# A change to a kernel

A Trainium2 kernel in Tile. Each change is traced through the code before it is run; then its result is given, and at the end why.

## The inputs

From the reference program:

~~~python
D_MODEL = 1024
BATCH = 1
SEQ = 512
DEPTH = 2
GRID_W = 64
CTX_LEN = 256
EPS = 1e-6
HEAD_DIM = 64
D_MIX = D_MODEL
W_GROUP = D_MIX // 4
SSD_HEADS = W_GROUP // HEAD_DIM
SSD_GROUPS = 2
SSD_STATE = 64
SSD_CONV = 5
SSD_CHUNK = 128
SSD_XBC = W_GROUP + 2 * SSD_GROUPS * SSD_STATE
COLS_A = W_GROUP + SSD_XBC + 2 * SSD_HEADS
HY_CH = W_GROUP
HY_ORDER = 2
HY_SHORT = 3
HY_EMB = 33
HY_BANDS = (HY_EMB - 1) // 2
HY_FILT = 64
HY_TARGET = 1e-2
HY_FAST_PCT = 0.3
HY_SLOW_PCT = 1.5
HY_MAX_DECAY = math.log(HY_TARGET) / HY_FAST_PCT
HY_MIN_DECAY = math.log(HY_TARGET) / HY_SLOW_PCT
COLS_B = (HY_ORDER + 1) * HY_CH
ATT_HEADS = W_GROUP // HEAD_DIM
ATT_KV = 2
COLS_ATT = ATT_HEADS * HEAD_DIM + 2 * ATT_KV * HEAD_DIM
WINDOW = 128
BLOCK = 128
ROPE_THETA = 10000.0
OFF_B = COLS_A
OFF_C = OFF_B + COLS_B
OFF_D = OFF_C + COLS_ATT
D_IN = OFF_D + COLS_ATT
D_FF = 4 * D_MODEL
kernel_name = 'hybrid_parallel_groups_flow_block'
~~~

The reference program's inputs, by name, type and shape:

~~~text
x: float32 [1, 512, 1024]
c: float32 [1, 1024]
ctx: float32 [1, 256, 1024]
c_ctx: float32 [1024]
w_mod: float32 [2, 1024, 6144]
b_mod: float32 [2, 6144]
norm_mix_pre: float32 [2, 1024]
norm_mix_post: float32 [2, 1024]
norm_mlp_pre: float32 [2, 1024]
norm_mlp_post: float32 [2, 1024]
w_in: float32 [2, 1024, 2568]
w_out: float32 [2, 1024, 1024]
ssd_conv_w: float32 [2, 5, 512]
ssd_conv_b: float32 [2, 512]
ssd_a_log: float32 [2, 2, 4]
ssd_dt_bias: float32 [2, 2, 4]
ssd_d: float32 [2, 4]
ssd_norm: float32 [2, 256]
hy_conv_w: float32 [2, 3, 768]
hy_conv_b: float32 [2, 768]
hy_w1: float32 [2, 33, 64]
hy_b1: float32 [2, 64]
hy_freq1: float32 [2, 64]
hy_w2: float32 [2, 64, 64]
hy_b2: float32 [2, 64]
hy_freq2: float32 [2, 64]
hy_w3: float32 [2, 64, 1024]
hy_b3: float32 [2, 1024]
hy_bias: float32 [2, 2, 256]
attn_sink: float32 [2, 4]
q_norm: float32 [2, 64]
k_norm: float32 [2, 64]
mlp_w1: float32 [2, 1024, 4096]
mlp_w2: float32 [2, 4096, 1024]
~~~

## The kernel

This version passes the check below. Parts that the changes do not touch are left out, as marked.

~~~python
import itertools
import math
from contextlib import ExitStack
import numpy as np
import concourse.bass as bass
import concourse.tile as tile
from concourse import mybir
from concourse.masks import make_identity
from concourse._compat import with_exitstack
F32 = mybir.dt.float32
F32R = mybir.dt.float32r
BF16 = mybir.dt.bfloat16
I32 = mybir.dt.int32
AF = mybir.ActivationFunctionType
ALU = mybir.AluOpType
AX = mybir.AxisListType
ADD, SUB, MUL = ALU.add, ALU.subtract, ALU.mult
D = 1024
SEQ = 512
CTX = 256
NTOK = SEQ + CTX
NT = NTOK // 128
DEPTH = 2
HD = 64
EPS = 1e-6
D_FF = 4096
GRID_W = 64
ROPE_THETA = 10000.0
HY_EMB = 33
HY_BANDS = 16
HY_TARGET = 1e-2
HY_MAX_DECAY = math.log(HY_TARGET) / 0.3
HY_MIN_DECAY = math.log(HY_TARGET) / 1.5
OFF_B, OFF_C, OFF_D = 776, 1544, 2056
WU = 264
NEG = -1.0e30
P_CW, P_CB, P_HW, P_HB, P_HBIAS = 0, 20, 24, 42, 48
P_NMIX, P_NMLP, P_BM, P_SN, P_B3 = 52, 60, 68, 100, 102
P_N = 110
R_DTB, R_AL, R_DS, R_SK, R_QN, R_KN, R_N = 0, 8, 16, 20, 24, 88, 152
def hi12(v):
    v = np.ascontiguousarray(v, np.float32)
    u = v.view(np.uint32)
    u = (u + np.uint32(0x7FF) + ((u >> np.uint32(12)) & np.uint32(1))) & np.uint32(0xFFFFF000)
    return u.view(np.float32)
def hilo(v):
    h = hi12(np.asarray(v, np.float64).astype(np.float32))
    lo = hi12((np.asarray(v, np.float64) - h).astype(np.float32))
    return h, lo
def shape_constants():
    out = {}
    for n in (SEQ, CTX):
# ... lines 53 to 57 left out
        F = np.stack([np.cos(th) + sg * np.sin(th), np.cos(th) - sg * np.sin(th)])
# ... lines 59 to 94 left out
    col = np.tile(np.arange(GRID_W, dtype=f32), SEQ // GRID_W)
# ... lines 96 to 109 left out
def layout(inp):
    f = {k: np.ascontiguousarray(v) for k, v in inp.items()}
    L = DEPTH
# ... lines 113 to 121 left out
    def cols(v, n):
        return v.reshape(L, n, 128).transpose(0, 2, 1)
# ... lines 124 to 140 left out
MARKS = None
PRIO_W = 4000
PM = (3, 2, 1)
SF = (5, 6, 8, 8)
W0 = (3, 2)
ME = (4, 1, 2)
EN = (("dve",), ("act", "dve"), ("dve",))
W2 = (1, 1, 2, 1)
W_IN_UNITS = (("dq", [(2056, 256)]), ("dkv", [(2312, 256)]), ("cq", [(1544, 256)]), ("ckv", [(1800, 256)]),
              ("h0", [(776, 256)]), ("h1", [(1032, 256)]), ("h2", [(1288, 256)]),
              ("z", [(0, 256), (768, 8)]), ("x0", [(256, 256)]), ("x1", [(512, 256)]))
def chain(*gens):
    for g in gens:
        yield from g
def cut(x, c0, n):
    return x[0][:, c0:c0 + n] if c0 < SEQ else x[1][:, c0 - SEQ:c0 - SEQ + n]
class K:
    def __init__(self, tc, A, out, taps, ctx, nlayers=DEPTH):
        self.tc, self.nc, self.A, self.out, self.taps = tc, tc.nc, A, out, taps
        self.nl = nlayers
        P = lambda n, b, **kw: ctx.enter_context(tc.tile_pool(name=n, bufs=b, **kw))
        self.cst = P("cst", 1)
        self.lp = P("lp", 1)
        self.raw_p = P("raw", 3)
# ... lines 165 to 167 left out
        self.pad = self.sm_p.tile([128, 24], F32, tag="pad", name="pad", bufs=1)
        self.n = 0
        self.st = ""
        self.lab = "setup"
        self.slots = {}
    def weave(self, *gens):
        live = [[g, n, self.st, self.lab] for g, n in gens]
        while live:
            for e in list(live):
                self.st = e[2]
                self.mark(e[3])
                for _ in range(e[1]):
                    if next(e[0], self) is self:
                        live.remove(e)
                        break
                e[2], e[3] = self.st, self.lab
    def do(self, *gens):
        for g in gens:
            for _ in g:
                pass
    def mark(self, label):
        self.lab = label
        if MARKS is not None:
            MARKS.append((label, int(self.nc.get_next_instruction_name().split("-")[-1])))
    def nm(self, s):
        self.n += 1
        return f"{s}_{self.n}"
    def push(self, name, tags, side="left", psum=False):
        kw = dict(space=bass.MemoryType.PSUM) if psum else dict(side=side)
        pool = self.tc.alloc_tile_pool(name=self.nm(name), bufs=1, reuse_waits="tile", **kw)
        for tag, v in tags.items():
            assert tag not in self.slots, tag
            self.slots[tag] = (pool,) + v
        return pool, list(tags)
    def pop(self, h):
        h[0].release()
        for t in h[1]:
            del self.slots[t]
    def a(self, tag, shape=None, dt=None):
        pool, w, d, b = self.slots[tag]
        shape = [128] + list((shape,) if isinstance(shape, int) else shape or (w,))
        assert int(np.prod(shape[1:])) <= w, (tag, shape)
        return pool.tile(shape, dt or d, tag=tag, name=self.nm(tag), bufs=b)
    def t2(self, shape=(128, 512), dt=F32):
        return self.t2_p.tile(list(shape), dt, tag="t", name=self.nm("t"))
    def sm(self, n, dt=F32, tag="s", bufs=None):
        if n > 8:
            bufs = {"s": 4, "ry": 2}.get(tag, 1)
        return self.sm_p.tile([128, n], dt, tag=f"{self.st}{tag}{n}", name=self.nm("s"), bufs=bufs)
    def pg(self):
        return self.a("pg")
    def hi(self, dst, src, eng="act"):
        if eng == "act":
            self.nc.scalar.activation(dst, src, AF.Copy)
        else:
            self.nc.vector.tensor_copy(dst, src)
    def lo(self, dst, src, h):
        self.nc.vector.tensor_tensor(dst, src, h.bitcast(F32), SUB)
    def rsqrt(self, ms, n, w=0):
# ... lines 227 to 234 left out
        for _ in range(3):
# ... lines 236 to 242 left out
    def rms_r(self, ss, n, width):
        ms = self.sm(n, F32, "ms", 4)
        self.nc.vector.tensor_scalar(ms, ss, 1.0 / width, EPS, MUL, ADD)
        return self.rsqrt(ms, n)
    def mm3(self, out, ah, al, bh, bl, first, last):
        mm = self.nc.tensor.matmul
        mm(out, ah, bh, start=first, stop=False)
        mm(out, ah, bl, start=False, stop=False)
        mm(out, al, bh, start=False, stop=last)
    def tap(self, name, ap, where=None):
        if name in self.taps:
            o = self.taps[name]
            self.nc.sync.dma_start(o if where is None else o[where], ap)
    def plan(self):
        A, U = self.A, []
# ... lines 258 to 272 left out
        self.upos = {k: i for i, (k, _) in enumerate(U)}
        self.utiles = {}
        self.unext = 0
    def mlp_order(self):
        o = [("a", 0, 0), ("a", 0, 1)]
        for f in range(1, 8):
            o += [("a", f, 0), ("b", f - 1, 0), ("b", f - 1, 1), ("a", f, 1)]
        return o + [("b", 7, 0), ("b", 7, 1)]
    def load_units(self, upto, prio=PRIO_W):
        nc = self.nc
        with self.tc.high_priority(offset=prio):
            while self.unext <= min(upto, len(self.units) - 1):
                key, halves = self.units[self.unext]
                hs = []
                for pcs in halves:
                    nk = pcs[0].shape[0] // 128
                    wd = 512 if nk == 2 else 256 if len(pcs) == 1 else WU
                    raw = self.raw_p.tile([128, nk, wd], F32, tag="r", name=self.nm("r"))
                    if key[1] == "o" and key[2] < 2:
                        sp = self.a("wx", (2, nk, wd))
                    else:
                        sp = self.wsp_p.tile([128, 2, nk, wd], F32R, tag="w", name=self.nm("w"))
                    n = 0
                    for ap in pcs:
                        w = ap.shape[1]
                        nc.sync.dma_start(raw[:, :, n:n + w], ap.rearrange("(k p) n -> p k n", p=128))
                        n += w
                    self.hi(sp[:, 0, :, :n], raw[:, :, :n])
                    self.lo(sp[:, 1, :, :n], raw[:, :, :n], sp[:, 0, :, :n])
                    hs.append(sp)
                self.utiles[key] = hs
                self.unext += 1
    def unit(self, *key, ahead=1):
        self.load_units(self.upos[key] + ahead)
        hs = self.utiles[key]
        def w(part, k, c0, n):
            return hs[k // 4][:, part, k % 4, c0:c0 + n]
        return w
    def tform(self, w, c0, XT, block, m=128):
        p = self.pg()
        mm = self.nc.tensor.matmul
        b0, bn = block
        for k in range(8):
            Xh, Xl = cut(XT[0][k], b0, bn), cut(XT[1][k], b0, bn)
            self.mm3(p[:m, :bn], w(0, k, c0, m), w(1, k, c0, m), Xh, Xl, k == 0, k == 7)
        return p
    def nform(self, w, c0, n, XT, t, out):
        for k in range(8):
            xh, xl = cut(XT[0][k], 128 * t, 128), cut(XT[1][k], 128 * t, 128)
            self.mm3(out, xh, xl, w(0, k, c0, n), w(1, k, c0, n), k == 0, k == 7)
    def nform2(self, ws, X, t, out):
        ts = slice(128 * t, 128 * t + 128)
        for k in range(4):
            w = ws[k // 2][:, :, k % 2]
            self.mm3(out, X[k][0][:, ts], X[k][1][:, ts], w[:, 0], w[:, 1], k == 0, k == 3)
    def setup(self):
        nc, A = self.nc, self.A
        self.ident = self.cst.tile([128, 128], F32, name="ident")
        make_identity(nc, self.ident)
        self.identr = self.cst.tile([128, 128], F32R, name="identr")
        nc.vector.tensor_copy(self.identr, self.ident)
        self.cT = self.cst.tile([128, 8, 2], F32, name="cT")
        nc.sync.dma_start(self.cT.rearrange("p k c -> p (k c)"), A["cT"])
        th = self.sm(16)
        nc.scalar.activation(th, self.cT.rearrange("p k c -> p (k c)"), AF.Tanh, scale=0.5)
        ch = self.sm(16)
        nc.vector.tensor_scalar(ch, self.cT.rearrange("p k c -> p (k c)"), 0.5, None, MUL)
        self.in_mlp = False
        self.one = self.cst.tile([128, 1], F32, name="one")
        nc.gpsimd.memset(self.one, 1.0)
        self.scT = self.cst.tile([128, 8, 2], F32, name="scT")
        nc.vector.scalar_tensor_tensor(self.scT.rearrange("p k c -> p (k c)"), th, 1.0, ch, ADD, MUL)
        self.jn = self.cst.tile([128, 1024], BF16, name="jn")
        self.pp = []
        for l in range(self.nl):
            t = self.cst.tile([128, P_N], F32, name=f"pp{l}")
            nc.sync.dma_start(t, A["pp"][l])
            self.pp.append(t)
        self.tri = self.cst.tile([128, 5, 128], F32, name="tri")
        self.rope = self.cst.tile([128, 2, 4, 64], F32, name="rope")
        self.wmask = self.cst.tile([128, 384], F32R, name="wmask")
        self.rows = self.cst.tile([128, DEPTH, R_N], F32, name="rows")
        self.xd = self.tc.dram_tile([NTOK, D], F32, name="xd")
        self.us_d = [self.tc.dram_tile([6, 128, NTOK], F32, name=f"us{l}") for l in range(self.nl)]
        self.xb_d = [self.tc.dram_tile([4, 128, NTOK], F32, name=f"xb{l}") for l in range(self.nl)]
        self.sz_d = [self.tc.dram_tile([NTOK, 256], F32, name=f"sz{l}") for l in range(self.nl)]
        self.y_d = [self.tc.dram_tile([4, 128, NTOK], F32, name=f"yy{l}") for l in range(self.nl)]
        self.spec = {(l, n): self.tc.dram_tile([n // 128, 128, 1024], F32, name=f"spec{l}_{n}")
                     for l in range(self.nl) for n in ((SEQ, CTX) if l < DEPTH - 1 else (SEQ,))}
        self.mods = {}
        self.gates = {}
    def setup2(self):
        nc, A = self.nc, self.A
        nc.sync.dma_start(self.tri.rearrange("p a b -> p (a b)"), A["tri"])
        nc.sync.dma_start(self.rope.rearrange("p a b c -> p (a b c)"), A["rope"])
        nc.gpsimd.dma_start(self.wmask, A["wmask"])
        for l in range(self.nl):
            nc.sync.dma_start(self.rows[:, l, :], A["rows"][l:l + 1].to_broadcast([128, R_N]))
    def mod_section(self, l, s):
        self.mark("mod_section")
        nc = self.nc
        self.st = "m"
        p = self.a("pmod" if "pmod" in self.slots else "pn" if "pn" in self.slots else "pg")
        for k in range(8):
            raw = self.a("wm") if "wm" in self.slots else self.raw_p.tile([128, 1024], F32, tag="r", name=self.nm("r"))
            nc.sync.dma_start(raw, self.A["w_mod"][l, 128 * k:128 * k + 128, 1024 * s:1024 * s + 1024])
            for q in range(4):
                nc.tensor.matmul(p[32 * q:32 * q + 2, 0:256], self.scT[:, k, :],
                                 raw[:, 256 * q:256 * q + 256], start=k == 0, stop=k == 7)
            yield
        ms = []
        for hf in range(2):
            m = self.t2()
            for q in range(2):
                r = 32 * (2 * hf + q)
                nc.scalar.activation(m[0:2, 256 * q:256 * q + 256], p[r:r + 2, 0:256], AF.Copy)
            ms.append(m)
        return ms
    def mod_sums(self, l, s, hf):
        nc = self.nc
        acc = self.a("x", (2, 512))
        for kp in range(4):
            self.mark("mod_section")
            raw = self.raw_p.tile([128, 2, 512], F32, tag="r", name=self.nm("r"))
            c0 = 1024 * s + 512 * hf
            nc.sync.dma_start(raw, self.A["w_mod"][l, 256 * kp:256 * kp + 256, c0:c0 + 512].rearrange("(k p) n -> p k n", p=128))
            for k in range(2):
                for c in range(2):
# ... lines 401 to 403 left out
                    else:
                        nc.vector.scalar_tensor_tensor(acc[:, c], raw[:, k], sc, acc[:, c], MUL, ADD)
            yield
        self.mark("mod_section")
        return acc
    def mod_rows(self, acc):
        nc = self.nc
        p = self.a("pn")
        for r in range(4):
            nc.tensor.matmul(p[32 * r:32 * r + 1, 0:256], self.one, acc[:, r // 2, 256 * (r % 2):256 * (r % 2) + 256],
                             start=True, stop=True)
        ms = [self.t2() for _ in range(2)]
        for r in range(4):
            nc.scalar.activation(ms[r // 2][0:1, 256 * (r % 2):256 * (r % 2) + 256], p[32 * r:32 * r + 1, 0:256], AF.Copy)
        return ms
    def mod_cols(self, l, s, idx, gain=None):
        nc = self.nc
        if self.in_mlp:
            ms = []
            for hf in range(2):
                ms.append(self.mod_rows((yield from self.mod_sums(l, s, hf))))
            p = self.a("pn")
            for k in range(8):
# ... lines 427 to 429 left out
        else:
            ms = yield from self.mod_section(l, s)
            p = self.a("pmod" if "pmod" in self.slots else "pn" if "pn" in self.slots else "pg")
            for k in range(8):
                c = 128 * (k % 4)
                nc.tensor.transpose(p[:, 2 * k:2 * k + 2], ms[k // 4][0:2, c:c + 128], self.ident[:2, :2])
        o = self.lp.tile([128, 8, 2], F32, tag=f"mod{idx}", name=self.nm("mod"), bufs=2)
# ... lines 437 to 439 left out
        if gain is not None:
            gn = self.pp[l][:, gain:gain + 8]
            nc.vector.scalar_tensor_tensor(o, o, 1.0, gn.unsqueeze(2).to_broadcast([128, 8, 2]), ADD, MUL)
        self.mods[l, idx] = o
        yield
    def mod_gate_rows(self, l, s, post, hf, ms, d):
        nc = self.nc
        c = 512 * hf
        for src in (self.A["b_mod"][l:l + 1, 1024 * s + c:1024 * s + c + 512], self.A[post][l:l + 1, c:c + 512]):
            rr = self.t2()
            nc.sync.dma_start(rr[0:2], src.to_broadcast([2, 512]))
            for m, pr, _ in ms:
                nc.vector.tensor_tensor(m[pr], m[pr], rr[pr], ADD if src.name == self.A["b_mod"].name else MUL)
        for m, pr, rows in ms:
            nc.gpsimd.dma_start(d[rows if isinstance(rows, slice) else slice(rows, rows + 1), c:c + 512], m[pr])
# ... lines 455 to 468 left out
    def mod_list(self, l):
        return [self.mod_gate(l, 2, "norm_mix_post"), self.mod_cols(l, 3, 2), self.mod_cols(l, 4, 3, P_NMLP),
                self.mod_gate(l, 5, "norm_mlp_post")]
    def mod_first(self, l):
        return [self.mod_cols(l, 0, 0), self.mod_cols(l, 1, 1, P_NMIX)]
    def gate(self, l, s, which):
        t = self.a("gt")
        self.nc.sync.dma_start(t, self.gates[l, s][which:which + 1].to_broadcast([128, 1024]))
        return t
    def pre_norm(self, xs, xrs):
        nc = self.nc
        self.st = "r"
        ss = self.sm(len(xs))
        for i, x in enumerate(xs):
            nc.scalar.activation(self.jn if xrs[i] is x else xrs[i], x, AF.Square, accum_out=ss[:, i:i + 1])
        r = self.rms_r(ss, len(xs), D)
        for i, x in enumerate(xs):
            nc.scalar.activation(xrs[i], x, AF.Copy, scale=r[:, i:i + 1])
    def new_xt(self, halves=(0, 1), need=True):
        return [[(self.a(f"xl{h}"), self.a(f"xc{h}") if need else None) for h in halves for _ in range(4)] for _ in range(2)]
    def push_xt(self, halves=(0, 1), need=True):
        tags = {}
        for h in halves:
            tags[f"xl{h}"] = (SEQ, F32R, 8)
            if need:
                tags[f"xc{h}"] = (CTX, F32R, 8)
        return self.push("xt", tags)
# ... lines 496 to 517 left out
        self.st = "f"
# ... lines 519 to 531 left out
    def filter_head(self):
        self.mark("filters")
        nc = self.nc
        self.st = "f"
# ... lines 536 to 538 left out
        for i in range(2):
            dst = self.a("fh")
            for n, o in seqs:
# ... lines 542 to 544 left out
                MAGIC = 12582912.0
# ... lines 546 to 551 left out
    def filter_tables(self, n):
        big = n == SEQ
        ts = []
        for i in range(4 if big else 1):
            t = self.a("ft")
            self.nc.gpsimd.dma_start(t, self.A["ker%d" % n][i])
            ts.append(t.rearrange("p (a b k) -> p a b k", a=2, b=2) if big else
                      t.rearrange("p (a b c k) -> p a b c k", a=2, b=2, c=2))
        return ts
    def filter_seq(self, l, n, tabs, v=""):
        self.mark("filter_seq")
        nc, A = self.nc, self.A
        self.st = "f"
        big = n == SEQ
# ... lines 566 to 570 left out
        for o in range(2):
# ... lines 572 to 595 left out
            for cs in range(2):
                X = [self.a("fx" + v, (nb, 256)) for _ in range(2)]
# ... lines 598 to 631 left out
    def conv(self, acc, ps, n, w, b, taps):
        nc = self.nc
        r = taps // 2
        u = self.t2()
        nc.scalar.activation(u[:, :n], ps[:, :n], AF.Copy)
        nc.scalar.activation(acc[:, :n], ps[:, :n], AF.Identity, scale=w[:, r:r + 1], bias=b)
        for j in range(taps):
            s = j - r
            if s == 0:
                continue
            t0, t1 = max(0, -s), n - max(0, s)
            nc.vector.scalar_tensor_tensor(acc[:, t0:t1], u[:, t0 + s:t1 + s], w[:, j:j + 1], acc[:, t0:t1], MUL, ADD)
    def hyena_in(self, l, XT):
# ... lines 645 to 647 left out
        for q in range(3):
            w = self.unit(l, f"h{q}")
            for c in range(2):
                m = 2 * q + c
                for o, n in blocks:
                    p = self.tform(w, 128 * c, XT, (o, n))
                    acc = self.t2()
                    self.conv(acc, p, n, self.pp[l][:, P_HW + 3 * m:P_HW + 3 * m + 3],
                              self.pp[l][:, P_HB + m:P_HB + m + 1], 3)
                    self.nc.gpsimd.dma_start(self.us_d[l][m][:, o:o + n], acc[:, :n])
    def hyena(self, l, n, off, YT):
        self.mark("hyena")
        nc, A = self.nc, self.A
        big = n == SEQ
        h = n // 2
        nk = n // 128
        nt = h // 128
        v = "" if big else "c"
        def tmp(shape):
            return self.a("hf", shape) if big else self.t2((128,) + shape)
        def bank(tag):
            return self.a(tag if big else "pc")
        z = [self.a("hz" + v)[:, :n] for _ in range(2)]
        for c in range(2):
            nc.sync.dma_start(z[c], self.us_d[l][c][:, off:off + n])
        for o in range(2):
            ft = {}
            def ftab(sg, tcx, hl, kc):
                i = kc if big else 0
                if i not in ft:
                    ft[i] = self.a("ht")
                    nc.gpsimd.dma_start(ft[i], A["fwd%d" % n][i])
                if big:
                    c0 = 512 * sg + 256 * tcx + 128 * hl
                else:
                    c0 = 512 * sg + 256 * hl + 128 * kc
                return ft[i][:, c0:c0 + 128]
            pq = []
            for c in range(2):
# ... lines 687 to 689 left out
                nc.vector.tensor_tensor(t[:, 1], z[c][:, 0:h], rev, SUB)
                pq.append(t)
            X = []
            for sg in range(2 if big else 1):
                p = bank("ph3")
                for b in range(4):
                    c = b % 2
                    src = pq[c][:, sg, 128 * (b // 2):128 * (b // 2) + 128] if big else pq[c][:, b // 2, :]
                    nc.tensor.transpose(p[:, 128 * b:128 * b + 128], src, self.ident)
                x = self.a("hx" + v, (2, 512))
                self.hi(x[:, 0], p)
                self.lo(x[:, 1], p, x[:, 0])
                X.append(x)
                yield
            def xs(sg, tcx, hl):
                c0 = 256 * (tcx if big else sg)
                return X[sg if big else 0][:, hl, c0:c0 + 256]
            uv = []
            for kc in range(nk):
                kt = tmp((2, 256))
                nc.sync.dma_start(kt, self.spec[l, n][kc].rearrange("p (s o c) -> p s o c", s=2, o=2)[:, :, o, :])
                p = bank("ph2")
                for sg in range(2):
                    for tcx in range(nt):
                        self.mm3(p[:, 256 * sg:256 * sg + 256], ftab(sg, tcx, 0, kc), ftab(sg, tcx, 1, kc),
                                 xs(sg, tcx, 0), xs(sg, tcx, 1), tcx == 0, tcx == nt - 1)
                pv = p.rearrange("p (s c) -> p s c", s=2)
                a, b = tmp((2, 256)), tmp((2, 256))
                nc.vector.tensor_tensor(a, pv, kt[:, 0:1, :].to_broadcast([128, 2, 256]), MUL)
                nc.vector.tensor_tensor(b, pv, kt[:, 1:2, :].to_broadcast([128, 2, 256]), MUL)
                nc.vector.tensor_tensor(a[:, 0], a[:, 0], b[:, 1], SUB)
                nc.vector.tensor_tensor(a[:, 1], a[:, 1], b[:, 0], ADD)
                u = self.a("hu" + v, (2, 512))
                af = a.rearrange("p s c -> p (s c)")
                self.hi(u[:, 0], af)
                self.lo(u[:, 1], af, u[:, 0])
                uv.append(u)
                yield
            if big:
                ps = [bank("ph3") for _ in range(2)]
            else:
                p = bank("pc")
                ps = [p[:, 0:n], p[:, n:2 * n]]
            for kc in range(nk):
                tb = self.a("ht")
                nc.gpsimd.dma_start(tb, A["inv%d" % n][kc])
                tb = tb.rearrange("p (a b t) -> p a b t", a=2, b=2)
                for c in range(2):
                    for sg in range(2):
                        cc = 256 * sg + 128 * c
                        po = ps[c][:, 256 * sg:256 * sg + 256] if big else ps[c]
                        self.mm3(po, uv[kc][:, 0, cc:cc + 128], uv[kc][:, 1, cc:cc + 128], tb[:, sg, 0, :], tb[:, sg, 1, :],
                                 kc == 0 and sg == 0 and (big or c == 0), kc == nk - 1 and sg == 1 and (big or c == 1))
                yield
            for c in range(2):
                gate = tmp((n,))
                nc.sync.dma_start(gate, self.us_d[l][2 + 2 * o + c][:, off:off + n])
                yv = tmp((n,))
                p = ps[c]
                if big:
                    dd = tmp((256,))
                    nc.scalar.activation(dd, p[:, 256:512], AF.Copy)
                    nc.vector.tensor_tensor(yv[:, 0:h], p[:, 0:256], dd, ADD)
                    nc.vector.tensor_tensor(yv[:, n - 1:h - 1:-1], p[:, 0:256], dd, SUB)
                    src = yv
                else:
                    src = p
                bias = self.pp[l][:, P_HBIAS + 2 * o + c:P_HBIAS + 2 * o + c + 1]
                nc.vector.scalar_tensor_tensor(yv, z[c], bias, src, MUL, ADD)
                if o == 0:
                    nc.vector.tensor_tensor(z[c], yv, gate, MUL)
                else:
                    nc.vector.tensor_tensor(yv, yv, gate, MUL)
                    yh = cut(YT[0][2 + c], off, n)
                    self.hi(yh, yv, "dve")
                    self.lo(cut(YT[1][2 + c], off, n), yv, yh)
                yield
    def ssd_in(self, l, XT):
        self.mark("ssd_in")
        nc = self.nc
        self.st = "g"
        need = l < DEPTH - 1
        lat, cx = (0, SEQ), (SEQ, CTX)
        pp = self.pp[l]
        w = self.unit(l, "z")
        dtr = self.lp.tile([128, NT, 8], F32, tag="dtr", name=self.nm("dtr"))
        for t in range(NT):
            p = self.pg()
            if t < 4 or need:
                self.nform(w, 0, 264, XT, t, p[:, :264])
                th, s = self.t2((128, 256)), self.t2((128, 256))
                nc.scalar.activation(th, p[:, 0:256], AF.Tanh, scale=0.5)
                nc.vector.scalar_tensor_tensor(s, th, 1.0, p[:, 0:256], ADD, MUL)
                nc.gpsimd.dma_start(self.sz_d[l][128 * t:128 * t + 128], s)
                nc.scalar.activation(dtr[:, t, :], p[:, 256:264], AF.Copy)
            else:
                if t == 4:
                    pd = self.tform(w, 256, XT, cx, 8)
                    dtT = self.t2((128, CTX))[:8]
                    nc.scalar.activation(dtT, pd[:8, :CTX], AF.Copy)
                nc.tensor.transpose(p[:, 0:8], dtT[:, 128 * (t - 4):128 * (t - 3)], self.ident[:8, :8])
                nc.scalar.activation(dtr[:, t, :], p[:, 0:8], AF.Copy)
        self.ssd_pre(l, dtr)
        self.mark("ssd_in")
        self.st = "g"
        wh = self.sm(24)
        nc.vector.tensor_scalar(wh, pp[:, P_CW:P_CW + 24], 0.5, None, MUL)
        for q in range(2):
            w = self.unit(l, f"x{q}")
            for c in range(2):
                m = 2 * q + c
                blocks = [lat, cx] if (need or m < 3) else [lat]
                for o0, nn in blocks:
                    p = self.tform(w, 128 * c, XT, (o0, nn))
                    acc, th = self.t2()[:, :nn], self.t2()[:, :nn]
                    self.conv(acc, p, nn, wh[:, 5 * m:5 * m + 5], wh[:, 20 + m:21 + m], 5)
                    nc.scalar.activation(th, acc, AF.Tanh)
                    nc.vector.scalar_tensor_tensor(acc, th, 1.0, acc, ADD, MUL)
                    nc.gpsimd.dma_start(self.xb_d[l][m][:, o0:o0 + nn], acc)
    def ssd_pre(self, l, dtr):
        self.mark("ssd")
        nc = self.nc
        self.st = "s"
        rows = self.rows[:, l, :]
        N8 = NT * 8
        L = lambda tag, shape: self.lp.tile(shape, F32, tag=tag, name=self.nm(tag))
        f2 = lambda a: a.rearrange("p t e -> p (t e)")
        v = L("sv", [128, NT, 8])
        nc.vector.tensor_tensor(v, dtr, rows[:, R_DTB:R_DTB + 8].unsqueeze(1).to_broadcast([128, NT, 8]), ADD)
        e, s, s2, q = (self.sm(N8) for _ in range(4))
        nc.vector.scalar_tensor_tensor(e, f2(v), -1.0, f2(v), MUL, ALU.max)
# ... lines 821 to 829 left out
        nc.vector.scalar_tensor_tensor(q, q, 2.0, s, MUL, MUL)
        dt = L("sdt", [128, NT, 8])
        nc.vector.scalar_tensor_tensor(f2(dt), f2(v), 0.0, q, ALU.max, ADD)
        ea = self.sm(8)
        nc.scalar.activation(ea, rows[:, R_AL:R_AL + 8], AF.Exp)
        da = L("sda", [128, NT, 8])
        nc.vector.scalar_tensor_tensor(da, dt, -1.0, ea.unsqueeze(1).to_broadcast([128, NT, 8]), MUL, MUL)
        p = self.a("pm")
        for i in range(5):
            nc.tensor.matmul(p[:, N8 * i:N8 * i + N8], self.tri[:, i, :], f2(da), start=True, stop=True)
        E = L("sE", [128, 5, NT, 8])
        nc.scalar.activation(E.rearrange("p a t e -> p (a t e)"), p[:, :5 * N8], AF.Exp)
        wd = L("swd", [128, NT, 8])
        nc.vector.tensor_tensor(wd[:, :, 0:4], dt[:, :, 0:4], E[:, 3, :, 0:4], MUL)
        nc.vector.tensor_tensor(wd[:, :, 4:8], dt[:, :, 4:8], E[:, 2, :, 4:8], MUL)
        eo = L("seo", [128, NT, 8])
        nc.vector.tensor_copy(eo[:, :, 0:4], E[:, 0, :, 0:4])
        nc.vector.tensor_copy(eo[:, :, 4:8], E[:, 1, :, 4:8])
        tot = L("stot", [128, NT, 2, 2])
        for gi in range(2):
            nc.vector.tensor_copy(tot[64 * gi:64 * gi + 64],
                                  E[64 * gi:64 * gi + 64, 4].rearrange("p t (d h) -> p t d h", d=2)[:, :, :, 2 * gi:2 * gi + 2])
        self.sp = dt, da, wd, eo, tot
    def ssd(self, l, YT):
        self.mark("ssd")
        nc = self.nc
        self.st = "s"
        need = l < DEPTH - 1
# ... lines 858 to 868 left out
        st = [self.a("st", (NT, 128)) for _ in range(2)]
# ... lines 870 to 889 left out
        before = {}
        for d, order in ((0, (4, 5, 0, 1, 2, 3)), (1, (5, 4, 3, 2, 1, 0))):
# ... lines 892 to 901 left out
        for seq in (((0, 4),) if not need else ((0, 4), (4, 2))):
            t0, cnt = seq
            ss = self.lp.tile([128, 4], F32, tag="sss", name=self.nm("sss"))
# ... lines 905 to 971 left out
    def strict(self, d):
        return self.tri[:, 3, :] if d == 0 else self.tri[:, 2, :]
    def qkv_in(self, l, br, XT, pre=()):
        self.mark("qkv_in")
        nc = self.nc
        need = l < DEPTH - 1
        qk = [self.a("qk", (2, 384)) for _ in range(3)]
        V = [self.a("V", (NT, 128)) for _ in range(2)]
        w = {}
        def part(nm, ts):
            if nm not in w:
                w[nm] = self.unit(l, br + nm, ahead=0 if pre else 1)
# ... lines 984 to 1004 left out
    def qk_prep(self, l, br, qk):
        self.mark("qk_prep")
        nc = self.nc
        self.st = "p"
        need = l < DEPTH - 1
        rows = self.rows[:, l, :]
        h0s = {t: (0 if (t < 4 or need) else 4) for t in range(NT)}
        if br == "d":
            ss = self.lp.tile([128, NT, 6], F32, tag="dss", name=self.nm("dss"))
# ... lines 1014 to 1019 left out
            r = self.lp.tile([128, NT, 6], F32, tag="drr", name=self.nm("drr"))
# ... lines 1021 to 1048 left out
    def qk_split(self, l, kv, qk):
        self.mark("qk_split")
        nc = self.nc
        need = l < DEPTH - 1
        QS = [self.a("QK") for _ in range(2)]
        KS = [self.a("QK") for _ in range(2)]
        for pair in range(3):
            SQ, SK = [], []
# ... lines 1057 to 1083 left out
    def attention(self, l, br, qk, V):
        ops = [self.qk_split(l, kv, qk) for kv in range(2)]
        for kv, (QS, KS) in enumerate(ops):
            self.attend(l, br, kv, QS, KS, V[kv], False)
            if l < DEPTH - 1:
                self.attend(l, br, kv, QS, KS, V[kv], True)
    def attend(self, l, br, kv, QS, KS, V, ctx_part):
        self.mark("attend")
        nc = self.nc
        self.st = "a"
# ... lines 1094 to 1098 left out
        yt = self.a("yt")
        for hh in range(2):
            h = 2 * kv + hh
            po = self.a("po")
            for pr in range(len(qts) // 2):
                pair = qts[2 * pr:2 * pr + 2]
                Ps = {}
                for t in pair:
# ... lines 1107 to 1132 left out
                    P = self.a("P")
# ... lines 1134 to 1168 left out
        nc.gpsimd.dma_start(self.y_d[l][(0 if win else 2) + kv][:, q0:q0 + nq], yt[:, :nq])
    def gated_norm(self, src, dst, gate):
        nc = self.nc
        self.st = "n"
        ss = self.sm(len(src))
        for i, y in enumerate(src):
            nc.scalar.activation(self.jn if dst[i] is y else dst[i], y, AF.Square, accum_out=ss[:, i:i + 1])
        r = self.rms_r(ss, len(src), D)
        for i, y in enumerate(src):
            nc.vector.scalar_tensor_tensor(dst[i], y, r[:, i:i + 1], gate, MUL, MUL)
    def residual(self, ts, ys, xsrc, last):
        nc = self.nc
        xs = []
        for t, y in zip(ts, ys):
            x = self.a("x")
            nc.sync.dma_start(x, xsrc(t))
            nc.vector.tensor_tensor(x, x, y, ADD)
            nc.gpsimd.dma_start((self.out if last else self.xd)[128 * t:128 * t + 128], x)
            xs.append(x)
        if not last:
            self.pre_norm(xs, ys)
    def x_in(self, l, t):
        if l == 0:
            return self.A["x"][128 * t:128 * t + 128] if t < 4 else self.A["ctx"][128 * t - 512:128 * t - 384]
        return self.xd[128 * t:128 * t + 128]
    QKV_TAGS = {"qk": (768, F32, 5), "V": (768, F32R, 4)}
    def run(self):
# ... lines 1196 to 1202 left out
        pp = self.push("pp", {"pf1": (512, F32, 2), "pf2": (512, F32, 2), "pf3": (512, F32, 1),
                              "pmod": (512, F32, 1), "pg": (512, F32, 2)}, psum=True)
        fl = self.push("filL", {"kd0": (512, F32, 8), "ko0": (512, F32, 4), "fk0": (512, F32, 2), "fx0": (1024, F32R, 4), "wm": (1024, F32, 6)})
        self.filter_loads()
        tb = self.filter_tables(SEQ)
        self.filter_head()
        def pre(pair):
            self.mark("pre")
            x2 = self.wsp_p.tile([128, 2, 4 * WU], F32, tag="w", name=self.nm("w"))
            xr2 = [x2[:, i, 0:1024] for i in range(2)]
            for i in range(2):
                nc.sync.dma_start(xr2[i], self.x_in(0, 2 * pair + i))
            self.pre_norm(xr2, xr2)
            return xr2
        xr = [pre(0)]
        self.weave((chain(self.mod_cols(0, 0, 0), self.mod_cols(0, 1, 1, P_NMIX)), W0[0]),
                   (self.filter_seq(0, SEQ, tb, "0"), W0[1]))
        self.pop(fl)
        XTp = self.push_xt()
        fa = self.push("qkv", self.QKV_TAGS)
        XT = self.new_xt()
        xr += [pre(1), pre(2)]
        for pair in range(3):
            self.mark("pre")
            self.pre_pair(xr[pair], pair, XT, self.mods[0, 1], self.mods[0, 0], EN[0])
        self.load_units(1, 0)
        if self.nl > 1:
            self.do(self.filter_seq(1, SEQ, tb))
        self.do(self.filter_seq(0, CTX, self.filter_tables(CTX)))
        self.setup2()
        self.qkv = self.qkv_in(0, "d", XT)
        self.pop(pp)
        self.pop(pf)
        for l in range(self.nl):
            XT, XTp, fa = self.layer(l, XT, XTp, fa)
    def layer(self, l, XT, XTp, fa):
        nc = self.nc
        need = l < DEPTH - 1
        nt = NT if need else 4
        n = 128 * nt
        more = l + 1 < self.nl
        ra = self.push("attR", {"P": (768, F32, 4), "tA": (512, F32, 1), "tP": (384, F32, 2), "yt": (512, F32, 1),
                                "QK": (768, F32R, 8), "pt": (1024, F32R, 2), "sqk": (256, F32R, 4)}, "right")
        pp = self.push("ppA", {"ps": (1024, F32, PM[2]), "po": (512, F32, 1), "pm": (512, F32, PM[0]), "pg": (512, F32, PM[1])}, psum=True)
        for br in "dc":
            if br == "c":
                self.qkv = self.qkv_in(l, br, XT)
            qk, V = self.qkv
            self.qk_prep(l, br, qk)
            self.attention(l, br, qk, V)
        self.hyena_in(l, XT)
        self.ssd_in(l, XT)
        self.pop(ra)
        self.pop(fa)
        self.pop(XTp)
        self.pop(pp)
        yp = self.push_xt((0,), need)
        sd = self.push("ssd", {"sb": (768, F32, 1), "sc": (2 * n, F32, 1), "sx": (768, F32, 3), "st": (768, F32, 2),
                               "sf": (512, F32, SF[0] if need else SF[2]), "sy": (256, F32, 3 if need else 6), "sz": (256, F32, 4)}, "right")
        hyt = {"hz": (512, F32, 2), "hf": (512, F32, SF[1] if need else SF[3]), "ht": (1024, F32R, 3 if need else 6), "hx": (1024, F32R, 2),
               "hu": (1024, F32R, 4)}
        if need:
            hyt.update({"hzc": (256, F32, 2), "hxc": (1024, F32R, 1), "huc": (1024, F32R, 2)})
        hy = self.push("hy", hyt, "right")
        pp = self.push("ppB", {"ps": (512, F32, 1), "psd": (512, F32, 2), "ph2": (512, F32, 1 if need else 2),
                               "ph3": (512, F32, 2), "pc": (512, F32, 1), "pg": (512, F32, 1)}, psum=True)
        YT = self.new_xt((0,), need)
        self.load_units(self.upos[l, "o", 3])
        hys = [(self.hyena(l, SEQ, 0, YT), W2[0])]
        mods = self.mod_list(l)[0 if l == 0 else ME[0]:3 if l == 0 and more else 9]
        if need:
            hys.append((self.hyena(l, CTX, SEQ, YT), W2[3]))
        if l + 1 < self.nl:
            mods += self.mod_first(l + 1)[:ME[1]]
        self.weave(*hys, (self.ssd(l, YT), W2[1]), (chain(*mods), W2[2]))
        self.pop(pp)
        self.pop(hy)
        self.pop(sd)
        yb = self.push_xt((1,), need)
        fin = self.push("fin", {"ya": (1024, F32, nt), "x": (1024, F32, 2), "gt": (1024, F32, 2 if need else 1),
                                "tn": (256, F32, 2)}, "right")
        wx = self.push("wx", {"wx": (2048, F32R, 4)}, "right")
        pn = self.push("ppN", {"pn": (512, F32, 2)}, psum=True)
        pp = self.push("ppC", {"py": (1024, F32, 3)}, psum=True)
        self.mark("ysplit")
        yb4 = self.new_xt((1,), need)
        YT = [YT[i] + yb4[i] for i in range(2)]
        for c in range(4):
            for o, nn in ((0, SEQ), (SEQ, CTX)) if need else ((0, SEQ),):
                y_ = self.t2()[:, :nn]
                nc.sync.dma_start(y_, self.y_d[l][c][:, o:o + nn])
                yh = cut(YT[0][4 + c], o, nn)
                self.hi(yh, y_, "dve")
                self.lo(cut(YT[1][4 + c], o, nn), y_, yh)
        for i in range(2):
            for c in range(8):
                for o, nn in ((0, SEQ), (SEQ, CTX)) if need else ((0, SEQ),):
                    self.tap(f"yt{l}_{i}", cut(YT[i][c], o, nn).bitcast(F32), (slice(128 * c, 128 * c + 128), slice(o, o + nn)))
        ys = [self.a("ya") for _ in range(nt)]
        def place(lc, pairs):
            new = [[self.a(f"x{lc}{h}") for h in range(2) for _ in range(4)] for _ in range(2)]
            for i in range(2):
                XT2[i][:] = [(x, None) for x in new[i]] if lc == "l" else [(x[0], y) for x, y in zip(XT2[i], new[i])]
            return [lambda t=t: self.pre_pair(ys[t:t + 2], t // 2, XT2, self.mods[l, 3], self.mods[l, 2], EN[1]) for t in pairs]
        XT2, todo = [[], []], []
        for t in range(0, nt, 2):
            self.w_out(l, YT, ys, t)
            self.residual((t, t + 1), ys[t:t + 2], lambda i: self.x_in(l, i), False)
            if t == 2:
                todo = place("l", (0, 2))
                if need:
                    for f in todo:
                        f()
        if need:
            todo = place("c", (4,))
        else:
            todo.pop(0)()
        self.pop(pp)
        self.pop(wx)
        hp = self.push("H", {"H": (n, F32R, 12)}, "right")
        pp = self.push("ppM", {"pg": (512, F32, 6)}, psum=True)
        r = self.mlp(l, XT2, (yb, yp), nt, more, todo[0])
        self.pop(hp)
        self.pop(fin)
        if more:
            fa = self.push("qkv", self.QKV_TAGS)
            self.qkv = self.qkv_in(l + 1, "d", r[0], r[2])
        self.pop(pp)
        self.pop(pn)
        return r[0], r[1], fa
    def w_out(self, l, YT, ys, t0):
        self.mark("w_out")
        order = (2, 3, 1, 0)
        if t0 == 0:
            for kp in order:
                self.unit(l, "o", kp, ahead=0)
        if t0 in (0, 4):
            self.gt = self.gate(l, 2, t0 // 4)
        py = []
        for t in (t0, t0 + 1):
            p = self.a("py")
            for q in range(2):
                for kp in order:
                    for k in range(2):
                        w = self.utiles[l, "o", kp][q][:, :, k]
                        yh, yl = (cut(YT[i][2 * kp + k], 128 * t, 128) for i in range(2))
                        self.mm3(p[:, 512 * q:512 * q + 512], yh, yl, w[:, 0], w[:, 1],
                                 kp == order[0] and k == 0, kp == order[-1] and k == 1)
            py.append(p)
            self.tap(f"y{l}", p, slice(128 * t, 128 * t + 128))
        self.gated_norm(py, ys[t0:t0 + 2], self.gt)
    def mlp(self, l, XT, XTp, nt, more, rest):
        nc = self.nc
        blocks = [(0, 512), (512, 256)] if nt == NT else [(0, 512)]
        H = {}
        def heads(f, ws):
            hs = [(w, c, self.a("H"), self.a("H")) for w in ws for c in range(2)]
            H.setdefault(f, []).extend(x[2:] for x in hs)
            return hs
        def up(hs, blocks):
            self.mark("mlp1")
            for o, nn in blocks:
                for w, c, hh, hl in hs:
                    p = self.tform(w, 128 * c, XT, (o, nn))
                    r = self.t2()[:, :nn]
                    nc.scalar.activation(r, p[:, :nn], AF.Relu)
                    nc.scalar.activation(hh[:, o:o + nn], r, AF.Square)
                    nc.vector.tensor_tensor(r, r, r, MUL)
                    self.lo(hl[:, o:o + nn], r, hh[:, o:o + nn])
        hs = heads(0, [self.unit(l, "a", 0, q, ahead=0) for q in range(2)])
        b0 = blocks if nt == NT else [(0, 256), (256, 256)]
        up(hs, b0[:1])
        rest()
        up(hs, b0[1:])
        ya = [self.a("ya") for _ in range(nt)]
        mods = iter(())
        if more:
            mods = chain(*(self.mod_list(l)[3:] if l == 0 else ()), *self.mod_first(l + 1)[ME[1]:], *self.mod_list(l + 1)[:ME[0]])
        self.in_mlp = True
        for ab, f, q in self.mlp_order()[2:-2]:
            w = self.unit(l, ab, f, q)
            for _ in itertools.islice(mods, ME[2]):
                pass
            if ab == "a":
                up(heads(f, [w]), blocks)
            else:
                self.mark("mlp2")
                for t in range(nt):
                    p = self.pg()
                    self.nform2(self.utiles[l, ab, f, q], H[f], t, p)
                    dst = ya[t][:, 512 * q:512 * q + 512]
                    if f == 0:
                        nc.scalar.activation(dst, p, AF.Copy)
                    else:
                        nc.vector.tensor_tensor(dst, p, dst, ADD)
        for _ in mods:
            pass
        self.in_mlp = False
        self.mark("mlp2")
        for h in XTp:
            self.pop(h)
# ... lines 1404 to 1406 left out
        if more:
            XTp = self.push_xt()
            XTn = self.new_xt()
        if not more:
            self.finish(l, ya, H[7], nt)
            return XTn, XTp, pre
        for t0 in range(0, nt, 2):
            if t0 in (0, 4):
                gt = self.gate(l, 5, t0 // 4)
            for q in range(2):
                for t in (t0, t0 + 1):
                    p = self.pg()
                    self.nform2(self.utiles[l, "b", 7, q], H[7], t, p)
                    dst = ya[t][:, 512 * q:512 * q + 512]
                    nc.vector.tensor_tensor(dst, p, dst, ADD)
            y2 = ya[t0:t0 + 2]
            self.gated_norm(y2, y2, gt)
            self.residual((t0, t0 + 1), y2, lambda i: self.xd[128 * i:128 * i + 128], not more)
            if more:
                pre.append(lambda y2=y2, t0=t0: self.pre_pair(y2, t0 // 2, XTn, self.mods[l + 1, 1], self.mods[l + 1, 0], EN[2]))
        return XTn, XTp, pre
    def finish(self, l, ya, H, nt):
        nc = self.nc
        self.st = "n"
        gts = [self.gate(l, 5, i) for i in range(1 + (nt > 4))]
        for t in range(nt):
            x = self.a("x")
            nc.sync.dma_start(x, self.xd[128 * t:128 * t + 128])
            hv = [slice(512 * q, 512 * q + 512) for q in range(2)]
            ms, yg = [], []
            for q in range(2):
                p = self.pg()
                self.nform2(self.utiles[l, "b", 7, q], H, t, p)
                y = ya[t][:, hv[q]]
# ... lines 1441 to 1456 left out
@with_exitstack
def build(ctx, tc, A, out, taps=None, nlayers=DEPTH):
    K(tc, A, out, taps or {}, ctx, nlayers).run()
def kernel(**inputs):
    import concourse.bacc as bacc
    from concourse.bass_utils import run_bass_kernel_spmd
    a = layout({k: np.asarray(v) for k, v in inputs.items()})
    nc = bacc.Bacc("TRN2", target_bir_lowering=False, num_devices=1)
    A = {k: nc.dram_tensor(f"in_{k}_dram", v.shape, mybir.dt.from_np(v.dtype), kind="ExternalInput").ap()
         for k, v in a.items()}
    out = nc.dram_tensor("out_0_dram", (SEQ, D), F32, kind="ExternalOutput").ap()
    with tile.TileContext(nc) as tc:
        build(tc, A, out)
    r = run_bass_kernel_spmd(nc, [{f"in_{k}_dram": v for k, v in a.items()}], core_ids=[0])
    return r.results[0]["out_0_dram"].reshape(1, SEQ, D)
~~~

## The check

Each version is built for the chip and then run in the instruction-level simulator with its race detector on. The run must end, and the outputs must be finite and agree with the reference within bounds. A version can fail by a data race, a semaphore race, a deadlock, NaN or inf, wrong values, a read of memory that it has not written, or a refusal by the build. The simulator fills memory that was never written with NaN and refuses most reads of bytes that still belong to an earlier tile. Tile gives a tile its slot at its first write; tiles of one tag take their slots in the order in which the code first writes them, while other ready work may be reordered; a deadlock over slots is found when the kernel is built.

## Change 1, to the kernel above

~~~diff
--- before.py
+++ after.py
@@ -357,6 +357,7 @@
         self.xb_d = [self.tc.dram_tile([4, 128, NTOK], F32, name=f"xb{l}") for l in range(self.nl)]
         self.sz_d = [self.tc.dram_tile([NTOK, 256], F32, name=f"sz{l}") for l in range(self.nl)]
         self.y_d = [self.tc.dram_tile([4, 128, NTOK], F32, name=f"yy{l}") for l in range(self.nl)]
+        self.part = [[self.tc.dram_tile([128, D], F32, name=f"part{l}_{t}") for t in range(NT)] for l in range(self.nl)]
         self.spec = {(l, n): self.tc.dram_tile([n // 128, 128, 1024], F32, name=f"spec{l}_{n}")
                      for l in range(self.nl) for n in ((SEQ, CTX) if l < DEPTH - 1 else (SEQ,))}
         self.mods = {}
@@ -1274,7 +1275,7 @@
             hys.append((self.hyena(l, CTX, SEQ, YT), W2[3]))
         if l + 1 < self.nl:
             mods += self.mod_first(l + 1)[:ME[1]]
-        self.weave(*hys, (self.ssd(l, YT), W2[1]), (chain(*mods), W2[2]))
+        self.weave(*hys, (self.ssd(l, YT), W2[1]), (chain(*mods), W2[2]), (self.w_part(l, nt), 1))
         self.pop(pp)
         self.pop(hy)
         self.pop(sd)
@@ -1284,21 +1285,9 @@
         wx = self.push("wx", {"wx": (2048, F32R, 4)}, "right")
         pn = self.push("ppN", {"pn": (512, F32, 2)}, psum=True)
         pp = self.push("ppC", {"py": (1024, F32, 3)}, psum=True)
-        self.mark("ysplit")
-        yb4 = self.new_xt((1,), need)
-        YT = [YT[i] + yb4[i] for i in range(2)]
-        for c in range(4):
-            for o, nn in ((0, SEQ), (SEQ, CTX)) if need else ((0, SEQ),):
-                y_ = self.t2()[:, :nn]
-                nc.sync.dma_start(y_, self.y_d[l][c][:, o:o + nn])
-                yh = cut(YT[0][4 + c], o, nn)
-                self.hi(yh, y_, "dve")
-                self.lo(cut(YT[1][4 + c], o, nn), y_, yh)
-        for i in range(2):
-            for c in range(8):
-                for o, nn in ((0, SEQ), (SEQ, CTX)) if need else ((0, SEQ),):
-                    self.tap(f"yt{l}_{i}", cut(YT[i][c], o, nn).bitcast(F32), (slice(128 * c, 128 * c + 128), slice(o, o + nn)))
         ys = [self.a("ya") for _ in range(nt)]
+        for t in range(nt):
+            nc.sync.dma_start(ys[t], self.part[l][t])
         def place(lc, pairs):
             new = [[self.a(f"x{lc}{h}") for h in range(2) for _ in range(4)] for _ in range(2)]
             for i in range(2):
@@ -1330,15 +1319,33 @@
         self.pop(pp)
         self.pop(pn)
         return r[0], r[1], fa
+    def w_part(self, l, nt):
+        self.mark("w_part")
+        nc = self.nc
+        self.st = "o"
+        for t in range(nt):
+            y = self.t2((128, 4, 128))
+            nc.sync.dma_start(y, self.y_d[l][:, :, 128 * t:128 * t + 128].rearrange("c p t -> p c t"))
+            Y = self.raw_p.tile([128, 2, 4, 128], F32R, tag="r", name=self.nm("r"))
+            self.hi(Y[:, 0], y)
+            self.lo(Y[:, 1], y, Y[:, 0])
+            for q in range(2):
+                p = self.a("pc" if l < DEPTH - 1 else "pg")
+                for c in (2, 3, 0, 1):
+                    w = self.utiles[l, "o", 2 + c // 2][q][:, :, c % 2]
+                    self.mm3(p, Y[:, 0, c], Y[:, 1, c], w[:, 0], w[:, 1], c == 2, c == 1)
+                o = self.t2()
+                nc.scalar.activation(o, p, AF.Copy)
+                nc.gpsimd.dma_start(self.part[l][t][:, 512 * q:512 * q + 512], o)
+                yield
     def w_out(self, l, YT, ys, t0):
         self.mark("w_out")
-        order = (2, 3, 1, 0)
+        order = (1, 0)
         if t0 == 0:
             for kp in order:
                 self.unit(l, "o", kp, ahead=0)
         if t0 in (0, 4):
             self.gt = self.gate(l, 2, t0 // 4)
-        py = []
         for t in (t0, t0 + 1):
             p = self.a("py")
             for q in range(2):
@@ -1348,9 +1355,9 @@
                         yh, yl = (cut(YT[i][2 * kp + k], 128 * t, 128) for i in range(2))
                         self.mm3(p[:, 512 * q:512 * q + 512], yh, yl, w[:, 0], w[:, 1],
                                  kp == order[0] and k == 0, kp == order[-1] and k == 1)
-            py.append(p)
-            self.tap(f"y{l}", p, slice(128 * t, 128 * t + 128))
-        self.gated_norm(py, ys[t0:t0 + 2], self.gt)
+            nc = self.nc
+            nc.vector.tensor_tensor(ys[t], p, ys[t], ADD)
+        self.gated_norm(ys[t0:t0 + 2], ys[t0:t0 + 2], self.gt)
     def mlp(self, l, XT, XTp, nt, more, rest):
         nc = self.nc
         blocks = [(0, 512), (512, 256)] if nt == NT else [(0, 512)]
~~~

### Trace

1. The hunks in order.
   - `setup` adds `self.part[l][t]`, DRAM tiles of [128, 1024] F32, one per layer and token tile.
   - The weave in `layer` gains `(self.w_part(l, nt), 1)`, placed last.
   - The `ysplit` block goes. With it go `new_xt((1,), need)`, the reads of `y_d` into `YT[4..7]` and the taps. In its place each `ys[t]` (tag `ya`) is filled from `part[l][t]` by a sync DMA.
   - `w_part` is new. It touches `y_d`, tag `t` of `t2_p`, tag `r` of `raw_p`, PSUM tag `pc` (layer 0) or `pg` (layer 1), units `o2` and `o3`, and `part`.
   - `w_out` shrinks to units 1 and 0, adds PSUM into `ys[t]`, and norms in place.

2. Indices of the split product. The old code put `y_d[l][c]` at `YT[i][4 + c]`, and `w_out` paired row `2 * kp + k` with unit `kp`. Row 4 + c therefore means kp = 2 + c // 2 and k = c % 2. `w_part` takes `self.utiles[l, "o", 2 + c // 2][q][:, :, c % 2]`, which agrees for c = 0..3. The loop order is (2, 3, 0, 1), with start at `c == 2` and stop at `c == 1`, the first and last of twelve matmuls. The output is [128, 512] F32, 2 KiB, exactly one bank.

3. Are units `o2` and `o3` loaded when `w_part` is traced? `self.load_units(self.upos[l, "o", 3])` stands before the weave. The unit order comes from `plan`, which is left out in part. `load_units` uses `self.a("wx", ...)` for `key[2] < 2`, and `wx` is pushed only after the weave; the old `w_out` walks (2, 3, 1, 0). Both agree with `o2` and `o3` coming first.

4. Operands. `y = self.t2((128, 4, 128))` is 512 F32 per partition, which is the normal size of the tag. `Y` is [128, 2, 4, 128], 1024 words, equal to the other `raw_p` tiles. `hi` runs on ScalarE from SBUF to SBUF, and `lo` on VectorE with the bitcast. Both matmul operands are F32R in SBUF. The DMA source has partition stride NTOK and contiguous runs of 128 elements. All are legal, and every byte of `Y` is written before a matmul reads it.

5. Who else holds `pc` in layer 0? The pool `ppB` gives `"pc": (512, F32, 1)`, a single slot. With `need` true the banks are 1 + 2 + 1 + 2 + 1 + 1 = 8, so the pool fits. The other user is `hyena(l, CTX, SEQ, YT)`, where `bank` returns `self.a("pc")` because `big` is false. The question is whether a `pc` tile of that generator stays live over a `yield`.

6. The steps of the context hyena, with n = 256 and nk = 2, for o = 0:
   - step 1: transposes into a `pc` tile, `hi`, `lo`, yield. The tile is finished.
   - steps 2 and 3: kc = 0 and 1, one `pc` tile each, read by the two MULs before the yield. Finished.
   - step 4: `p = bank("pc")`, call it D, then the matmuls of kc = 0, yield. D is open.
   - step 5: the matmuls of kc = 1 into D, yield.
   - step 6: c = 0, `gate = tmp((n,))`, its DMA, `yv = tmp((n,))`, then `scalar_tensor_tensor(yv, z[c], bias, src, MUL, ADD)` with `src = p` inside D.
   - step 7: the same for c = 1, the last reader of D.

   So D lives from step 4 to step 7, over three yields.

7. The same rounds for `w_part`. The weights are 1 and 1 (`W2[3]` is 1), so both generators advance one step a round, with `w_part` after the hyena. It yields once per q:
   - round 1: t = 0, q = 0; round 2: t = 0, q = 1; round 3: t = 1, q = 0. Each takes a `pc` tile after a closed hyena tile, so these are harmless.
   - round 4: t = 1, q = 1. `p = self.a("pc")` makes tile E, whose first matmul follows D's first write in tag order. Then `o = self.t2()` is written by `nc.scalar.activation(o, p, AF.Copy)`.
   - round 12: t = 5, q = 1, the last one, so `w_part` is certainly alive in round 4 and through rounds 5 to 7.

8. Does E waiting for D merely delay things? E's first write needs D's only slot, and D is released after its reader in round 7. The remaining matmuls of hyena step 5 could be scheduled ahead, since other ready work may be reordered. On the `pc` tag alone, therefore, there is no cycle; the tags needed by hyena steps 6 and 7 decide.

9. In the context case `tmp` is `self.t2((128,) + shape)`, so `gate` and `yv` come from tag `t` of `t2_p`, the tag that holds `w_part`'s `o`. Tiles of one tag are first written in code order. Round 4's `o` precedes round 6's `gate` and `yv`. The chain is:
   - the `yv` of round 6 cannot be first written before the `o` of round 4;
   - that `o` is written only from E, after E's twelve matmuls;
   - E's first matmul needs the `pc` slot held by D;
   - D is released only after `yv` of rounds 6 and 7 has been computed from it.

   The cycle closes. The number of `t2_p` bufs, set in left-out lines, does not matter: the cycle rests on the order of first writes, not on their count.

10. Could priority break it? In the printed lines `high_priority` is used only around `load_units`; nothing printed here moves the hyena's `t` tiles ahead of `o`. The `big` hyena uses tag `hf` for `tmp`, so it does not take part. The earlier code had no such link, because `pc` belonged to the context hyena alone among the printed users and `mod_section` falls to `pg` here.

11. Layer 1. `w_part` uses `pg` there. `mods` is the empty tail of `mod_list(l)[4:9]`, and `hyena` with `big` uses `ph2` and `ph3`. The printed part of `ssd` does not show its tags. There is no cycle of this kind in the printed lines.

12. The later hunks. `ys[t]` is filled whole from `part[l][t]`, whose two column halves were written by the gpsimd DMAs on a tracked DRAM tile, so Tile orders the read after them. `nc.vector.tensor_tensor(ys[t], p, ys[t], ADD)` has one PSUM input, within the one-PSUM-tensor limit that the Trainium skill's PSUM page gives for VectorE. `gated_norm` with `dst[i] is y` squares into `self.jn`, so the data survives to the in-place multiply. `YT` now has four entries and `order = (1, 0)` indexes 0 to 3. `place` still takes 8 tiles of each tag. These hold.

13. Weighing. Numerically the split looks right, and the new operands are legal. The fault of step 9 is met while layer 0's weave is scheduled, ahead of any simulation, and it holds on every schedule that keeps tag order. The forecast is a slot deadlock between `pc` and the `t` tag, found at build.

Verdict before the run: it deadlocks (chance of passing: 4 in 100).

### Result

The version deadlocked.

~~~text
DeadlockException: Deadlock detected!
Tile pc_1186_5450 (needed by I-5451, InstMatmult from kernel.py::249) is waiting for a slot of tag 'pc' of pool 'ppB_1083' (bufs=1); all of that tag's slots are held by pc_1178_5409.
Tile pg_1205_5540 (needed by I-5543, InstMatmult from kernel.py::381) is waiting for a slot of tag 'pg' of pool 'ppB_1083' (bufs=1); all of that tag's slots are held by pg_1128_5188.
Tile ht_1396_6486 (needed by I-6487, InstDMACopy from kernel.py::680) is waiting for a slot of tag 'ht' of pool 'hy_1082' (bufs=3); all of that tag's slots are held by ht_1275_5905, ht_1327_6157, ht_1344_6244.
If the tiles on a line above must be live at the same time, raise bufs= for their tag or give some of them another tag.
  line 1475, in kernel: with tile.TileContext(nc) as tc:
~~~

## Trying a fix

Step 9 found this. Held pc_1178_5409 is tile D, waiting pc_1186_5450 is tile E, and I-5451 is E's first matmul in `mm3`. The `pg` line (line 381, `mod_section`) and the `ht` line (680, `ftab`) are likely followers of it. `ph2` holds no tile over a `yield`.

~~~diff
--- before.py
+++ after.py
@@ -1331,5 +1331,5 @@
             self.lo(Y[:, 1], y, Y[:, 0])
             for q in range(2):
-                p = self.a("pc" if l < DEPTH - 1 else "pg")
+                p = self.a("ph2" if l < DEPTH - 1 else "pg")
                 for c in (2, 3, 0, 1):
                     w = self.utiles[l, "o", 2 + c // 2][q][:, :, c % 2]
~~~

In layer 0 `ph2` belongs to the large hyena, whose two MULs finish each tile before its yield; `w_part` copies its own tile out before yielding too. One buffer then suffices in code order, and `pc` returns to the context hyena. PSUM stays at eight banks. What remains is the extra `t` tiles against a count in left-out lines, the extra `r` tiles against the three bufs of `raw_p`, the left-out body of `ssd`, and faults that the build never reached. These weigh little. Chance of passing: 82 in 100.

The patched version passed the check.

The run confirms that drawing layer 0's `w_part` banks from `ph2` is enough in the simulator; the patched version was not run on a chip. The patch cures the fault for the check and keeps the whole change. In layer 0 `w_part` now takes turns with the large hyena on the one `ph2` slot, instead of with the context hyena on the one `pc` slot. A tag of their own for the context hyena's `gate` and `yv` would likely cut the `t` link too, untested.

## Why change 1 failed

The rule comes from the section on the check: first writes within a tag follow code order. So a tile that must wait for a slot also holds back every later tile of the tag that its own result is written to, even where the slot's holder needs one of them. In the kernel before change 1, only the context hyena among the printed code used `pc`, so no printed `t` tile first written between its open bank and its readers waited for that bank's slot.

On a chip. The build stops while the instructions are being ordered, so no program exists and nothing reaches a chip.

The trace in hindsight. The forecast held, and for the right cause. Step 9 decided it, with step 6 giving the lifetime over three `yield`s and step 7 the interleaving. Round 4 is likely the round; the message prints no round.

Step 4 is false in "equal to the other `raw_p` tiles": a unit of two pieces, such as `z`, takes `WU` = 264 columns, and with four k per half that is 1056 words against 1024. Nothing depends on it.

Step 3 rested partly on the left-out `plan`. Step 11 is too wide in saying that the printed part of `ssd` does not show its tags: it shows `st` and `sss`, while its PSUM tags and most of its other tags are hidden. Its layer 1 finding rested on left-out `ssd` lines too; the failing version never ran it, and the patched version, which leaves layer 1 on `pg`, passed with it. The same run bears out steps 2 and 12, and the legality of the operands in step 4, in the simulator.

To carry over. When a new generator is woven in beside others and shares a tag whose slots can all be held, check whether another generator keeps a tile of that tag open over a `yield` while its later readers write a second tag, and whether the newcomer writes that second tag earlier in code order from a tile that waits for the held slot.
